# Recalibrated emission-time cost model with shared-port tracking, and the long causal convolution's running sum moved to PSUM

A Trainium2 kernel in Tile, reviewed for correctness before it was run.

## The reference

~~~python
import jax, jax.numpy as jnp
from jax import lax
import numpy as np
D_MODEL = 1024
BATCH = 1
SEQ = 512
DEPTH = 2
DEC_BATCH = 8
DEC_SEQ = 1
PAST_LEN = 4096
PAGE_SIZE = 128
RET_HEADS = 4
RET_WIDTH = D_MODEL // 2
RET_DV = RET_WIDTH // RET_HEADS
RET_DK = RET_DV // 2
CONV_A_WIDTH = D_MODEL // 4
CONV_A_K = 31
CONV_C_WIDTH = D_MODEL - RET_WIDTH - CONV_A_WIDTH
CONV_C_K = 3
MIX_WIDTH = RET_WIDTH + CONV_A_WIDTH + CONV_C_WIDTH
IN_SPLITS = (RET_HEADS * RET_DK, RET_HEADS * RET_DK, RET_WIDTH, RET_WIDTH,
             CONV_A_WIDTH, CONV_A_WIDTH, CONV_C_WIDTH, CONV_C_WIDTH, CONV_C_WIDTH)
IN_WIDTH = sum(IN_SPLITS)
D_FF = ((8 * D_MODEL // 3 + 255) // 256) * 256
RET_CHUNK = 128
ROPE_BASE = 10000.0
EPS = 1e-6
kernel_name = "hybrid_retention_conformer_shortconv_decoder_step"
def _rmsnorm(x, g):
    xf = x.astype(jnp.float32)
    y = xf * lax.rsqrt(jnp.mean(xf * xf, axis=-1, keepdims=True) + EPS)
    return (y * g.astype(jnp.float32)).astype(x.dtype)
def _layernorm(x, g, b):
    xf = x.astype(jnp.float32)
    mu = jnp.mean(xf, axis=-1, keepdims=True)
    var = jnp.mean(jnp.square(xf - mu), axis=-1, keepdims=True)
    y = (xf - mu) * lax.rsqrt(var + EPS)
    return (y * g.astype(jnp.float32) + b.astype(jnp.float32)).astype(x.dtype)
def _rope(x, pos):
    half = x.shape[-1] // 2
    inv = ROPE_BASE ** (-jnp.arange(half, dtype=jnp.float32) / half)
    ang = pos[:, None] * inv[None, :]
    cos = jnp.cos(ang)[None, :, None, :]
    sin = jnp.sin(ang)[None, :, None, :]
    xf = x.astype(jnp.float32)
    x1, x2 = xf[..., :half], xf[..., half:]
    return jnp.concatenate([x1 * cos - x2 * sin, x1 * sin + x2 * cos], axis=-1).astype(x.dtype)
def _retention(q, k, v, s0, chunk):
    B, L, H, DK = q.shape
    DV = v.shape[-1]
    nc = L // chunk
    dt = q.dtype
    log_g = jnp.log(1.0 - jnp.exp2(-5.0 - jnp.arange(H, dtype=jnp.float32)))
    idx = jnp.arange(chunk, dtype=jnp.float32)
    diff = idx[:, None] - idx[None, :]
    dmat = jnp.where(diff[None] >= 0, jnp.exp(jnp.maximum(diff, 0.0)[None] * log_g[:, None, None]), 0.0).astype(dt)
    read_dec = jnp.exp((idx + 1.0)[:, None] * log_g[None, :]).astype(dt)
    upd_dec = jnp.exp((chunk - 1.0 - idx)[:, None] * log_g[None, :]).astype(dt)
    chunk_dec = jnp.exp(chunk * log_g).astype(dt)
    def to_chunks(t):
        return jnp.moveaxis(t.reshape(B, nc, chunk, H, t.shape[-1]), 1, 0)
    def step(s, inp):
        qi, ki, vi = inp
        scores = jnp.einsum('bnhd,bmhd->bhnm', qi, ki) * dmat[None]
        o = (jnp.einsum('bhnm,bmhe->bnhe', scores, vi)
             + jnp.einsum('bnhd,bhde->bnhe', qi, s) * read_dec[None, :, :, None])
        s = (s * chunk_dec[None, :, None, None]
             + jnp.einsum('bmhd,bmhe->bhde', ki * upd_dec[None, :, :, None], vi))
        return s, o
    s_new, o = lax.scan(step, s0, (to_chunks(q), to_chunks(k), to_chunks(v)))
    o = jnp.moveaxis(o, 0, 1).reshape(B, L, H, DV)
    return o, s_new
def _causal_dwconv(x, buf, w):
    K, C = w.shape
    xp = jnp.concatenate([buf, x], axis=1)
    y = lax.conv_general_dilated(xp, w[:, None, :], window_strides=(1,), padding='VALID',
                                 dimension_numbers=('NWC', 'WIO', 'NWC'), feature_group_count=C)
    return y, xp[:, -(K - 1):, :]
def _layer(x, c, s_ret, buf_a, buf_c, pos,
           ada_w, ada_b, g_pre_mix, g_post_mix, g_pre_ffn, g_post_ffn,
           w_in, w_out, ret_gn_g, conv_a_w, conv_a_b, conv_a_ln_g, conv_a_ln_b,
           conv_c_w, ffn_w1, ffn_w3, ffn_w2):
    B, L, _ = x.shape
    mod = jax.nn.silu(c) @ ada_w + ada_b
    sh_m, sc_m, gt_m, sh_f, sc_f, gt_f = [m[:, None, :] for m in jnp.split(mod, 6, axis=-1)]
    h = _rmsnorm(x, g_pre_mix) * (1.0 + sc_m) + sh_m
    proj = h @ w_in
    bounds = np.cumsum(IN_SPLITS)[:-1].tolist()
    q, k, v, g, a_val, a_gate, cb, cc, cx = jnp.split(proj, bounds, axis=-1)
    q = _rope(q.reshape(B, L, RET_HEADS, RET_DK), pos)
    k = _rope(k.reshape(B, L, RET_HEADS, RET_DK), pos) * (RET_DK ** -0.5)
    v = v.reshape(B, L, RET_HEADS, RET_DV)
    chunk = RET_CHUNK if L % RET_CHUNK == 0 else L
    o_ret, s_ret_new = _retention(q, k, v, s_ret, chunk)
    o_ret = _layernorm(o_ret, ret_gn_g.reshape(RET_HEADS, RET_DV), jnp.zeros_like(ret_gn_g).reshape(RET_HEADS, RET_DV))
    o_ret = o_ret.reshape(B, L, RET_WIDTH) * jax.nn.silu(g)
    u = a_val * jax.nn.sigmoid(a_gate)
    ua, buf_a_new = _causal_dwconv(u, buf_a, conv_a_w)
    o_a = jax.nn.silu(_layernorm(ua + conv_a_b, conv_a_ln_g, conv_a_ln_b))
    z = cc * cx
    zc, buf_c_new = _causal_dwconv(z, buf_c, conv_c_w)
    o_c = cb * zc
    mix = jnp.concatenate([o_ret, o_a, o_c], axis=-1) @ w_out
    x = x + gt_m * _rmsnorm(mix, g_post_mix)
    h = _rmsnorm(x, g_pre_ffn) * (1.0 + sc_f) + sh_f
    f = (jax.nn.silu(h @ ffn_w1) * (h @ ffn_w3)) @ ffn_w2
    x = x + gt_f * _rmsnorm(f, g_post_ffn)
    return x, s_ret_new, buf_a_new, buf_c_new
def setup_inputs(seed: int = 0) -> dict:
    key = jax.random.key(seed)
    ks = jax.random.split(key, 24)
    f32 = jnp.float32
    n = lambda k, shape, s: (jax.random.normal(k, shape, f32) * s)
    return {
        "x_prompt": n(ks[0], (BATCH, SEQ, D_MODEL), 1.0),
        "x_sample": n(ks[1], (DEC_BATCH, DEC_SEQ, D_MODEL), 1.0),
        "c_prompt": n(ks[2], (BATCH, D_MODEL), 1.0),
        "c_sample": n(ks[3], (DEC_BATCH, D_MODEL), 1.0),
        "state_ret": n(ks[4], (DEPTH, DEC_BATCH, RET_HEADS, RET_DK, RET_DV), 0.5),
        "state_conv_a": n(ks[5], (DEPTH, DEC_BATCH, CONV_A_K - 1, CONV_A_WIDTH), 0.5),
        "state_conv_c": n(ks[6], (DEPTH, DEC_BATCH, CONV_C_K - 1, CONV_C_WIDTH), 0.5),
        "ada_w": n(ks[7], (DEPTH, D_MODEL, 6 * D_MODEL), 0.5 * D_MODEL ** -0.5),
        "ada_b": n(ks[8], (DEPTH, 6 * D_MODEL), 0.01),
        "norm_pre_mix": 1.0 + n(ks[9], (DEPTH, D_MODEL), 0.05),
        "norm_post_mix": 1.0 + n(ks[10], (DEPTH, D_MODEL), 0.05),
        "norm_pre_ffn": 1.0 + n(ks[11], (DEPTH, D_MODEL), 0.05),
        "norm_post_ffn": 1.0 + n(ks[12], (DEPTH, D_MODEL), 0.05),
        "w_in": n(ks[13], (DEPTH, D_MODEL, IN_WIDTH), D_MODEL ** -0.5),
        "w_out": n(ks[14], (DEPTH, MIX_WIDTH, D_MODEL), MIX_WIDTH ** -0.5),
        "ret_gn_g": 1.0 + n(ks[15], (DEPTH, RET_WIDTH), 0.05),
        "conv_a_w": n(ks[16], (DEPTH, CONV_A_K, CONV_A_WIDTH), CONV_A_K ** -0.5),
        "conv_a_b": n(ks[17], (DEPTH, CONV_A_WIDTH), 0.01),
        "conv_a_ln_g": 1.0 + n(ks[18], (DEPTH, CONV_A_WIDTH), 0.05),
        "conv_a_ln_b": n(ks[19], (DEPTH, CONV_A_WIDTH), 0.01),
        "conv_c_w": n(ks[20], (DEPTH, CONV_C_K, CONV_C_WIDTH), CONV_C_K ** -0.5),
        "ffn_w1": n(ks[21], (DEPTH, D_MODEL, D_FF), D_MODEL ** -0.5),
        "ffn_w3": n(ks[22], (DEPTH, D_MODEL, D_FF), D_MODEL ** -0.5),
        "ffn_w2": n(ks[23], (DEPTH, D_FF, D_MODEL), D_FF ** -0.5),
    }
def reference(x_prompt, x_sample, c_prompt, c_sample, state_ret, state_conv_a, state_conv_c,
              ada_w, ada_b, norm_pre_mix, norm_post_mix, norm_pre_ffn, norm_post_ffn,
              w_in, w_out, ret_gn_g, conv_a_w, conv_a_b, conv_a_ln_g, conv_a_ln_b,
              conv_c_w, ffn_w1, ffn_w3, ffn_w2):
    Bp, Lp, _ = x_prompt.shape
    Ls = x_sample.shape[1]
    dt = x_prompt.dtype
    pos_p = jnp.arange(Lp, dtype=jnp.float32)
    pos_s = PAST_LEN + jnp.arange(Ls, dtype=jnp.float32)
    yp, ys = x_prompt, x_sample
    ret_p, ca_p, cc_p, ret_s, ca_s, cc_s = [], [], [], [], [], []
    for l in range(DEPTH):
        params = (ada_w[l], ada_b[l], norm_pre_mix[l], norm_post_mix[l], norm_pre_ffn[l],
                  norm_post_ffn[l], w_in[l], w_out[l], ret_gn_g[l], conv_a_w[l], conv_a_b[l],
                  conv_a_ln_g[l], conv_a_ln_b[l], conv_c_w[l], ffn_w1[l], ffn_w3[l], ffn_w2[l])
        s0 = jnp.zeros((Bp, RET_HEADS, RET_DK, RET_DV), dt)
        ba0 = jnp.zeros((Bp, CONV_A_K - 1, CONV_A_WIDTH), dt)
        bc0 = jnp.zeros((Bp, CONV_C_K - 1, CONV_C_WIDTH), dt)
        yp, sr, ba, bc = _layer(yp, c_prompt, s0, ba0, bc0, pos_p, *params)
        ret_p.append(sr); ca_p.append(ba); cc_p.append(bc)
        ys, sr, ba, bc = _layer(ys, c_sample, state_ret[l], state_conv_a[l], state_conv_c[l], pos_s, *params)
        ret_s.append(sr); ca_s.append(ba); cc_s.append(bc)
    return (yp, ys, jnp.stack(ret_p), jnp.stack(ca_p), jnp.stack(cc_p),
            jnp.stack(ret_s), jnp.stack(ca_s), jnp.stack(cc_s))
_drawn_inputs = setup_inputs
def setup_inputs(seed=0):
    import zlib
    import numpy as np
    out = dict(_drawn_inputs(seed))
    spreads = {}
    factors = {'norm_post_ffn': 2.734,
     'ret_gn_g': 4.195,
     'conv_a_b': 8.0,
     'conv_a_ln_g': 5.775,
     'conv_a_ln_b': 8.0}
    for name, (base, spread) in spreads.items():
        noise = np.random.default_rng([zlib.crc32(name.encode()), seed]).standard_normal(out[name].shape)
        drawn = base * np.exp(spread * noise) if base else spread * noise
        out[name] = __import__('jax').numpy.asarray(drawn.astype(out[name].dtype))
    for name, factor in factors.items():
        out[name] = (out[name] * factor).astype(out[name].dtype)
    return out
~~~

## The kernel before

This version passed the check below.

Parts that the change does not touch are left out, as marked.

~~~python
import heapq
from contextlib import ExitStack
import concourse.bass as bass
import concourse.tile as tile
from concourse import mybir
from concourse._compat import with_exitstack
F32 = mybir.dt.float32
F32R = mybir.dt.float32r
AF = mybir.ActivationFunctionType
ALU = mybir.AluOpType
AX = mybir.AxisListType
PSUM = bass.MemoryType.PSUM
DEPTH = 2
D = 1024
KT = 8
T = 520
HW = 260
NP_ = 512
NB = 8
NF = 22
EPS = 1e-6
PAR = {}
_o = 0
for _n, _w in (("ada_b", 48), ("g_pre_mix", 8), ("g_post_mix", 8), ("g_pre_ffn", 8), ("g_post_ffn", 8),
               ("gn_g", 4), ("ln_g", 2), ("ln_b", 2), ("ca_b", 2), ("ca_w", 62), ("cc_w", 6)):
    PAR[_n] = (_o, _o + _w)
    _o += _w
NPAR = _o
CON = {}
_o = 0
for _n, _w in (("pick", 32), ("ident", 128), ("cen", 130), ("updec", 4), ("gam", 2), ("gamc", 2), ("mask", 8), ("sgn", 2)):
    CON[_n] = (_o, _o + _w)
    _o += _w
NCON = _o
Q0, K0, V0, G0, AV0, AG0, CB0, CC0, CX0 = 0, 2, 4, 8, 12, 14, 16, 18, 20
class Bg:
    def __init__(self, gen):
        self.gen = gen
        self.done = False
        self.wake = 0.0
class Clock:
    def __init__(self):
        self.now = 0.0
        self.heap = []
        self.seq = 0
        self.free = {"V": 0.0, "S": 0.0, "G": 0.0, "D": 0.0}
        self.tiles = {}
        self.table = None
        self.crit = 0
    def start(self, gen, delay=0.0):
        b = Bg(gen)
        self._push(b, delay)
        return b
    def _push(self, b, delay):
        if isinstance(delay, tuple):
            b.wake = max(self.now, delay[0])
        else:
            b.wake = self.now + (delay or 0.0)
        self.seq += 1
        heapq.heappush(self.heap, (b.wake, self.seq, b))
    def _step(self, b):
        try:
            self._push(b, next(b.gen))
        except StopIteration:
            b.done = True
    def to(self, t):
        while self.heap and self.heap[0][0] <= t:
            w, _, b = heapq.heappop(self.heap)
            self.now = max(self.now, w)
            self._step(b)
        self.now = max(self.now, t)
    def wait(self):
        self.to(max(self.now, self.heap[0][0]))
    def join(self, b):
        while not b.done:
            self.wait()
    @staticmethod
    def span(ap):
        dims = list(ap.ap)
        row = dims[0][0]
        lo = ap.offset % row if row else ap.offset
        return ap.tensor.name, lo, lo + sum(st * (n - 1) for st, n in dims[1:]) + 1
    def ready(self, *aps):
        r = 0.0
        for ap in aps:
            nme, lo, hi = self.span(ap)
            for a, b, t in self.tiles.get(nme, ()):
                if a < hi and lo < b and t > r:
                    r = t
        return r
    def wrote(self, ap, t):
        nme, lo, hi = self.span(ap)
        v = self.tiles.get(nme, ())
        dims = list(ap.ap)[1:]
        parts = [(lo, hi)]
        if len(dims) > 1 and dims[0][1] <= 16:
            inner = sum(st * (n - 1) for st, n in dims[1:]) + 1
            if inner < dims[0][0]:
                parts = [(lo + i * dims[0][0], lo + i * dims[0][0] + inner) for i in range(dims[0][1])]
        for lo, hi in parts:
            v = [e for e in v if not (lo <= e[0] and e[1] <= hi)]
            v.append((lo, hi, t))
        self.tiles[nme] = v
    def at(self, *aps, lead=0.0):
        return (self.ready(*aps) - lead,)
    def idle(self, eng, lead=0.3):
        return (self.free[eng] - lead,)
    def pick(self, ins, costs):
        r = self.ready(*ins)
        return min(costs, key=lambda c: max(self.free[c[0]], r) + c[1])[0]
class Eng:
    COST = {"V": (0.07, 1 / 960), "S": (0.07, 1 / 1200), "G": (0.16, 0.0021)}
    SET = {AF.Silu: 1, AF.Abs_reciprocal_sqrt: 2, AF.Sigmoid: 3}
    def __init__(self, ck, key, eng):
        self.ck, self.key, self.eng = ck, key, eng
    def __getattr__(self, op):
        f = getattr(self.eng, op)
        def call(*args, **kw):
            f(*args, **kw)
            ck, key = self.ck, self.key
            out = kw["out"] if "out" in kw else args[0]
            ins = [v for v in list(args[1:]) + [v for k, v in kw.items() if k != "out"] if hasattr(v, "tensor")]
            c0, c1 = self.COST[key]
            n = 1
            for st, m in list((kw["in_"] if op == "tensor_reduce" else out).ap)[1:]:
                n *= m
            cost = c0 + c1 * n
            if op == "scalar_tensor_tensor":
                cost += 0.06
            if op == "activation":
                t = self.SET.get(kw["func"])
                if t and t != ck.table:
                    ck.table = t
                    cost += 1.28
                if len(ins) > 1:
                    cost += 0.1
            s = max(ck.free[key], ck.ready(*ins) + 0.1)
            ck.free[key] = s + cost
            ck.wrote(out, s + cost)
        return call
@with_exitstack
def hybrid_decoder_kernel(ctx: ExitStack, tc: tile.TileContext, xT, cT, st_ret, st_ca, st_cc, ada0, w0, ada_w, w_in, w_out,
                          w1, w3, w2, par_d, con_d, rope_d, dec_d,
                          yT, o_ret_p, o_ca_p, o_cc_p, o_ret_s, o_ca_s, o_cc_s):
    nc = tc.nc
    PE = nc.tensor
    ck = Clock()
    V, S, G = Eng(ck, "V", nc.vector), Eng(ck, "S", nc.scalar), Eng(ck, "G", nc.gpsimd)
    EN = {"V": V, "G": G}
    at = ck.at
    PL = 0.2
    def atp(*aps):
        return ck.at(*aps, lead=-PL)
    mult, add, sub = ALU.mult, ALU.add, ALU.subtract
    cp = ctx.enter_context(tc.tile_pool(name="cp", bufs=1))
    lp = ctx.enter_context(tc.tile_pool(name="lp", bufs=1))
    sp = ctx.enter_context(tc.tile_pool(name="sp", bufs=1))
    pp = ctx.enter_context(tc.tile_pool(name="pp", bufs=8, space=PSUM))
    ctx.enter_context(tc.manual_schedule())
    uid = [0]
    def nm(s):
        uid[0] += 1
        return f"{s}{uid[0]}"
    def slot(dt=F32, shape=(128, 2, T)):
        return sp.tile(list(shape), dt, tag="s", bufs=22, name=nm("s"))
    def tmp():
        return sp.tile([128, HW], F32, tag="t", bufs=9, name=nm("t"))
    def tmpr():
        return sp.tile([128, HW], F32R, tag="t", bufs=9, name=nm("t"))
    def bank():
        return pp.tile([128, 512], F32, tag="ps", name=nm("ps"))
    tiled = [False]
    def mm(out, lhsT, rhs, start, stop):
        ck.now = max(ck.now, ck.ready(lhsT, rhs) + 0.1)
        PE.matmul(out, lhsT, rhs, start=start, stop=stop, skip_group_check=True)
        m, n = lhsT.free_size(), rhs.free_size()
        if m >= 128 and tiled[0]:
            ck.now += 0.09
        tiled[0] = m < 128
        ck.now += (n / 2400 if rhs.dtype == F32R else n * m / 76800 if m < 128 else max(n / 600, 0.21)) + 0.003
        ck.wrote(out, ck.now)
    def tr(out, in_, n):
        ck.now = max(ck.now, ck.ready(in_) + 0.1)
        PE.transpose(out, in_, ident[:n, :n])
        ck.now += 0.11
        ck.wrote(out, ck.now)
    def dma(out, in_, after=0.0):
        nc.sync.dma_start(out=out, in_=in_)
        t = max(ck.free["D"], after + 1.3, ck.now + 1.3)
        if bass.MemoryType.DRAM not in str(in_.space):
            t = max(t, ck.ready(in_))
        t += max(out.size() * 4 / 360e3, 0.65)
        ck.free["D"] = t
        if bass.MemoryType.DRAM not in str(out.space):
            ck.wrote(out, t + 1.2)
    def either(out, in0, in1, op):
        n = out.free_size()
        e = ck.pick((in0, in1), (("V", 0.07 + n / 960 + (PEN if ck.crit and n > 600 else 0)), ("G", 0.16 + 0.0021 * n)))
        EN[e].tensor_tensor(out=out, in0=in0, in1=in1, op=op)
    cin = tmp()[:, 0:72].rearrange("p (k r) -> p k r", k=KT)
    dma(cin, cT)
    con = cp.tile([128, NCON], F32, name="con")
    par = [cp.tile([128, NPAR], F32, name=f"par{l}") for l in range(DEPTH)]
    X = cp.tile([128, KT, T], F32, name="X")
    def load_x(h, a):
        dma(X[:, a:a + 4, h * HW:(h + 1) * HW], xT[:, a:a + 4, h * HW:(h + 1) * HW])
    load_x(0, 0)
    load_x(0, 4)
    dma(con, con_d)
    dma(par[0], par_d[0])
    def cc(name):
        a, b = CON[name]
        return con[:, a:b]
    ident, cenx = cc("ident"), cc("cen")
    cen = cenx[:, 0:128]
    epsb = cp.tile([128, 1], F32, name="epsb")
    V.memset(epsb, EPS)
    dummy = cp.tile([128, 1], F32, name="dummy")
    sc = cp.tile([128, KT, 32], F32, name="sc")
    V.memset(sc, 0.0)
    S.activation(out=sc[:, :, 0:9], in_=cin, func=AF.Silu)
    one1024 = cp.tile([128, 128], F32, name="one1024")
    G.memset(one1024, 1.0 / 1024)
    one128 = cp.tile([128, 128], F32, name="one128")
    G.memset(one128, 1.0 / 128)
    one256 = cp.tile([128, 128], F32, name="one256")
    G.memset(one256, 1.0 / 256)
    sel = cp.tile([128, 512], F32R, name="sel")
    sel4 = cp.tile([128, 9], F32, name="sel4")
    gb0 = cp.tile([128, KT], F32, name="gb0")
# ... lines 231 to 238 left out
    def make_gneg(l):
        a, b = PAR["g_pre_mix"][0], PAR["ln_g"][1]
        g = cp.tile([128, b - a], F32, name=f"gneg{l}")
# ... lines 242 to 247 left out
    modT = [cp.tile([128, 48, 9], F32, name=f"modT{l}") for l in range(DEPTH)]
    cf = [{n: cp.tile([128, KT, 9], F32, name=f"cf_{n}{l}") for n in ("Bm", "Am", "Bf", "Af")} for l in range(DEPTH)]
    def raw_tile():
        return sp.tile([128, 1024], F32, tag="raw", bufs=3, name=nm("raw"))
    KB = 2
    def ada(l, g, gap):
        ps = None
        for k in range(0, KT, KB):
            ts = []
            for u in range(2 * KB):
                r = slot(F32, (128, 1024))
                c0 = g * 2048 + (u % 2) * 1024
                k1 = k + u // 2
                dma(r, ada_w[l, k1 * 128:(k1 + 1) * 128, c0:c0 + 1024], ck.now)
                ts.append(r)
            yield (max(ck.now + gap, at(*ts)[0]),)
            if ps is None:
                ps = bank()
            for k1 in range(k, k + KB):
                for c in range(4):
# ... lines 268 to 273 left out
        yield atp(msf[:, 0:512])
        pt = bank()
        for b in range(4):
            tr(pt[:, b * 128:(b + 1) * 128], msf[:, b * 128:(b + 1) * 128], 128)
# ... lines 278 to 304 left out
    class SumSq:
# ... lines 306 to 330 left out
        def rstd_last(self, q):
            while self.left:
                yield 0.1
            yield at(*self.a)
            ps = bank()
            mm(ps[:, :HW], one1024, self.a[0], True, False)
            mm(ps[:, :HW], one1024, self.a[1], False, False)
            yield at(q)
            mm(ps[:, :HW], one1024, q, False, True)
            yield at(ps[:, :HW])
            y0, t2 = self.a
            yield from newton(ps[:, :HW], y0, t2)
            self.r = y0
        def rstd(self):
# ... lines 345 to 348 left out
            yield atp(self.a[1])
            ps = bank()
            mm(ps[:, :HW], one1024, self.a[1], True, True)
            yield at(ps[:, :HW])
# ... lines 353 to 355 left out
    def h_tile():
        return sp.tile([128, KT, 2, HW], F32R, tag="hh", bufs=2, name=nm("H"))
# ... lines 358 to 368 left out
    def h_u(l, h, H, r, B, sh0, m):
        n = npr(h)
        c0 = h * HW
        u = tmp()
        V.scalar_tensor_tensor(out=u[:, :n], in0=X[:, m, c0:c0 + n], scalar=cf[l][B][:, m, 0:1], in1=r[:, :n],
                               op0=mult, op1=mult)
        S.activation(out=H[:, m, 0, :n], in_=u[:, :n], func=AF.Identity, bias=modT[l][:, sh0 + m, 0:1])
# ... lines 376 to 380 left out
    def pre_h(l, h, H, r, B, sh0, ok):
        if h == 1:
            h_sample(l, H, r, B, sh0, slice(0, KT))
        def lo(t, u):
            yield at(H[:, t, 0, :npr(h)])
            h_lo(l, h, H, sh0, t, u)
            ok.add(t)
        ck.crit += 1
        for t in range(KT):
            while len(ok) < t - AH:
                yield 0.05
            ck.start(lo(t, h_u(l, h, H, r, B, sh0, t)))
            yield ck.idle("V")
        ck.crit -= 1
    def post_tile(l, h, r, A, Y, m):
        n = npr(h)
        c0 = h * HW
        z = tmp()
        V.scalar_tensor_tensor(out=z[:, :n], in0=Y[:, h, m, :n], scalar=cf[l][A][:, m, 0:1], in1=r[:, :n],
                               op0=mult, op1=mult)
        either(X[:, m, c0:c0 + n], X[:, m, c0:c0 + n], z[:, :n], add)
    def post_sample(l, r, A, Y):
        n = npr(1)
# ... lines 404 to 408 left out
    class Chain:
# ... lines 410 to 413 left out
        def tail(self, ss, q, Y):
# ... lines 415 to 419 left out
            G.tensor_tensor(out=X[:, :, NP_:T], in0=X[:, :, NP_:T], in1=zs, op=add)
            x = lambda m: X[:, m, HW:NP_]
            for e, ms in ((V, (0, 1)), (G, (2,)), (V, (3, 4)), (G, (5,)), (V, (6,)), (V, (7,))):
                z = {m: tmp() for m in ms}
# ... lines 424 to 431 left out
        def run(self, l, h, ss, A, Y, nxt):
# ... lines 433 to 443 left out
            s2 = SumSq()
            ck.crit += 1
            for t in range(KT):
                post_tile(l, h, r, A, Y, t)
                s2.later(X[:, t, cols(h)])
                yield ck.idle("V")
            ck.crit -= 1
            yield from s2.rstd()
            nl, B, sh0 = nxt
            self.H = h_tile()
            yield from pre_h(nl, h, self.H, s2.r, B, sh0, self.ok)
        def need(self, k=KT - 1):
            while k not in self.ok:
                ck.wait()
    specs = []
    def spec(src, n=8, tag="w", eng=None):
        specs.append((src, n, tag, eng or V))
        return len(specs) - 1
    raws, units = {}, {}
    nraw, nunit = [0], [0]
    held = [0]
    def ensure_raw(i, after=0.0):
        while nraw[0] <= min(i, len(specs) - 1):
            src, n, tag, _ = specs[nraw[0]]
            r = raw_tile()
# ... lines 469 to 472 left out
    hht = [None]
    def free_unit(key):
        i = U[key]
        del units[i]
        if specs[i][2] == "w":
            wlive[0] -= 1
    def ensure_unit(i, must=0):
        while nunit[0] <= min(i, len(specs) - 1):
# ... lines 481 to 490 left out
            if tag == "w":
                hi = sp.tile([128, 1024], F32R, tag="w", bufs=8, name=nm("wh"))
                lo = sp.tile([128, 1024], F32R, tag="w", bufs=8, name=nm("wl"))
            elif tag == "s":
                hi, lo = slot(F32R, (128, 1024)), slot(F32R, (128, 1024))
            else:
                e = int(tag[1])
                if e == 0:
                    hht[0] = sp.tile([128, 4, 1024], F32R, tag="hh", bufs=2, name=nm("wq"))
                hi, lo = hht[0][:, 2 * e], hht[0][:, 2 * e + 1]
            def prep(j=j, hi=hi[:, :w], lo=lo[:, :w], raw=raw[:, :w]):
# ... lines 502 to 505 left out
                if j + 3 < held[0]:
                    ensure_raw(j + 3, ck.ready(lo))
            units[j] = (hi, lo, ck.start(prep()))
            nunit[0] += 1
    def mm3(ps, unit, j, hi, lo, first, last, n=HW):
        w = slice(j * 128, (j + 1) * 128)
        ck.to(max(ck.now, ck.ready(unit[0][:, w], unit[1][:, w], hi, lo)))
        mm(ps[:, :n], unit[0][:, w], hi, first, False)
        mm(ps[:, :n], unit[0][:, w], lo, False, False)
        mm(ps[:, :n], unit[1][:, w], hi, False, last)
        ck.to(ck.now)
    def split(dst_hi, dst_lo, src):
        S.copy(out=dst_hi, in_=src)
        V.tensor_tensor(out=dst_lo, in0=src, in1=dst_hi, op=sub)
    class Mixing:
# ... lines 521 to 535 left out
        def begin(self):
# ... lines 537 to 541 left out
                b = s[:, 544:544 + 248].rearrange("p (b k) -> p b k", b=NB)
                self.ba.append(b)
                G.memset(s[:, 0:30], 0.0)
                dma(b[:, :, 0:30], st_ca[l, :, t])
            self.bc = lp.tile([128, 2, NB, 3], F32, tag="bc", name=nm("bc"))
            dma(self.bc[:, :, :, 0:2], st_cc[l])
            self.st["ua"] = slot()
        def begin_qk(self):
            self.rope = slot()
            dma(self.rope, rope_d)
        def begin_ret(self):
            self.dec = slot(F32, (128, 1040))
            dma(self.dec[:, 0:768], dec_d)
        def conv_part(self, b, pb, u, w):
            for i, j in enumerate(range(25, 31)):
                p = pb[:, i % 2, 0:NP_] if i else b
                S.activation(out=p, in_=u[:, j:j + NP_], func=AF.Copy, scale=w(j))
                if i:
                    yield at(p)
                    G.tensor_tensor(out=b, in0=b, in1=p, op=add)
                yield max(ck.idle("S", 0.0), ck.idle("G", 1.0))
        def conv_a(self):
            l = self.l
            ua = self.st["ua"]
            cb, pb = slot(), slot()
            for t in range(2):
                w = lambda j: pr(l, "ca_w", t * 31 + j)
                a = ua[:, t, 0:NP_]
                u = self.ut[t]
                V.tensor_scalar(out=a, in0=u[:, 0:NP_], scalar1=w(0), scalar2=pr(l, "ca_b", t), op0=mult, op1=add)
                dma(o_ca_p[l, :, t], u[:, 512:542])
                dma(o_ca_s[l, :, t], self.ba[t][:, :, 1:31])
                yield ck.idle("V", 0.0)
                part = ck.start(self.conv_part(cb[:, t, 0:NP_], pb, u, w))
                for j in range(1, 25):
                    V.scalar_tensor_tensor(out=a, in0=u[:, j:j + NP_], scalar=w(j), in1=a, op0=mult, op1=add)
                    yield ck.idle("V", 0.0)
                while not part.done:
                    yield 0.3
                yield at(cb[:, t, 0:NP_])
                V.tensor_tensor(out=a, in0=a, in1=cb[:, t, 0:NP_], op=add)
                pd = tmp()
                pd3 = pd[:, 0:248].rearrange("p (b k) -> p b k", b=NB)
                wv = pr(l, "ca_w")[:, t * 31:(t + 1) * 31]
                V.tensor_tensor(out=pd3, in0=self.ba[t], in1=wv.unsqueeze(1).to_broadcast([128, NB, 31]), op=mult)
                V.tensor_reduce(out=ua[:, t, NP_:T], in_=pd3, axis=AX.X, op=add)
                V.tensor_scalar(out=ua[:, t, NP_:T], in0=ua[:, t, NP_:T], scalar1=pr(l, "ca_b", t),
                                scalar2=None, op0=add)
                if t == 0:
                    while "u1" not in self.st:
                        yield 0.5
                yield 1.0
            for h in range(2):
                cs = cols(h)
                d = ua[:, :, cs]
                s = tmp()
                either(s, d[:, 0], d[:, 1], add)
                yield atp(s)
                ps = bank()
                mm(ps[:, :HW], one256, s, True, True)
                yield at(ps[:, :HW])
                V.tensor_tensor(out=d, in0=d, in1=ps[:, :HW].unsqueeze(1).to_broadcast([128, 2, HW]), op=sub)
                yield at(d)
                q0, q1 = tmp(), tmp()
                S.activation(out=q0, in_=d[:, 0], func=AF.Square)
                S.activation(out=q1, in_=d[:, 1], func=AF.Square)
                yield at(q0, q1)
                either(q0, q0, q1, add)
                yield atp(q0)
                pv = bank()
                mm(pv[:, :HW], one256, q0, True, True)
                yield at(pv[:, :HW])
# ... lines 614 to 639 left out
        def ret(self):
            l, st = self.l, self.st
            while "qn" not in st or "kn" not in st:
                yield 0.5
            yield at(st["qn"], st["kn"])
# ... lines 645 to 648 left out
            ks = lp.tile([64, 2, 128], F32R, tag="ks", name=nm("ks"))
            vs = lp.tile([64, 2, 128], F32R, tag="vs", name=nm("vs"))
            qb = lp.tile([128, 2, 2 * NB, 2], F32, tag="qb", name=nm("qb"))
# ... lines 652 to 664 left out
            for c in range(4):
                cs = slice(c * 128, (c + 1) * 128)
                ps = bank()
                for hp in range(2):
                    tr(ps[:, hp * 128:(hp + 1) * 128], kn[:, hp, cs], 128)
# ... lines 670 to 672 left out
                yield ck.idle("V")
            ps = bank()
            for hp in range(2):
                for j in range(2):
# ... lines 677 to 688 left out
            for hp in range(2):
                pj = [bank(), bank()]
                for c in range(4):
                    cs = slice(c * 128, (c + 1) * 128)
                    for j in range(2):
                        mm(pj[j][:, cs], kn[64 * j:64 * j + 64, hp, cs], qn[64 * j:64 * j + 64, hp, cs], True, True)
                for j in range(2):
# ... lines 696 to 699 left out
                    yield ck.idle("V")
            while "v" not in st or "vdone" not in st:
                yield 0.5
            vv = st["v"]
            yield at(*vv)
            vt = [slot(F32, (128, 2, 4, 130)), slot(F32, (128, 2, 4, 130))]
            for c in range(4):
                cs = slice(c * 128, (c + 1) * 128)
                ps = bank()
                for h in range(4):
                    tr(ps[:, h * 128:(h + 1) * 128], vv[h // 2][:, h % 2, cs], 128)
# ... lines 711 to 723 left out
            yield atp(vb)
            ps = bank()
            for h in range(4):
                hp, j = divmod(h, 2)
# ... lines 728 to 736 left out
            for c in range(4):
                ps = bank()
                for hp in range(2):
                    for j in range(2):
# ... lines 741 to 759 left out
            for hp in range(2):
                pj = [bank(), bank()]
                for c in range(4):
                    cs = slice(c * 128, (c + 1) * 128)
                    for j in range(2):
                        mm(pj[j][:, cs], vt[c // 2][:, c % 2, 2 * hp + j, 0:128], sT[hp][:, j, cs], True, c == 0)
                    for j in range(2 if c else 0):
                        r = slice(64 * j, 64 * j + 64)
                        mm(pj[j][:, cs], Sc[r, c - 1, hp, 0:128], qd[r, hp, cs], False, True)
                    if c % 2:
                        yield 0.01
# ... lines 771 to 775 left out
            yield atp(*sq)
            pv = bank()
            for h in range(4):
                mm(pv[32 * h:32 * h + 32, :], one128[:, 0:32], sq[h // 2][:, h % 2, 0:NP_], True, True)
# ... lines 780 to 790 left out
            for h in range(4):
                ps = bank()
                mm(ps, sel[:, h * 128:(h + 1) * 128], rr[:, 1, 0:NP_], True, True)
                yield at(ps)
# ... lines 795 to 797 left out
            SS = [slot(F32, (128, NB, 128)) for _ in range(2)]
            for hp in range(2):
                dma(SS[hp], st_ret[l, :, hp])
            for hp in range(2):
# ... lines 802 to 805 left out
                for b2 in range(2):
                    ps = bank()
                    mm(ps, ks[:, hp, :], bd[:64, b2 * 4:b2 * 4 + 4, :].rearrange("p b d -> p (b d)"), True, True)
                    yield at(ps)
# ... lines 810 to 813 left out
            yield atp(*SS)
            po = bank()
            for hp in range(2):
                for b2 in range(2):
# ... lines 818 to 823 left out
            yield atp(w[:, 0, 0:512])
            po = bank()
            p0 = CON["pick"][0]
            for b in range(4):
                mm(po[:, b * 64:b * 64 + 64], w[:, 0, b * 128:b * 128 + 128], con[:, p0 + b * 8:p0 + b * 8 + 64], True, True)
# ... lines 829 to 832 left out
            yield atp(os[:, 0:32])
            pd = bank()
            mm(pd[:, 0:32], cen, os[:, 0:32], True, True)
            yield at(pd[:, 0:32])
            S.activation(out=os[:, 32:64], in_=pd[:, 0:32], func=AF.Square)
            yield atp(os[:, 32:64])
            pv = bank()
            mm(pv[:, 0:32], one128, os[:, 32:64], True, True)
            yield at(pv[:, 0:32])
# ... lines 842 to 846 left out
            yield 0.5
            while "gdone" not in st:
                yield 0.5
            for h in range(4):
# ... lines 851 to 862 left out
        def done(self, m, h, ps):
# ... lines 864 to 866 left out
            cs = cols(h)
            c0 = h * HW
            if AG0 <= m < AG0 + 2:
                s = tmp()
                S.activation(out=s, in_=p, func=AF.Sigmoid)
                sg[m - AG0, h] = s
            elif AV0 <= m < AV0 + 2:
                t = m - AV0
                s = sg.pop((t, h))
                V.tensor_tensor(out=self.ut[t][:, 30 + c0:30 + c0 + n], in0=ps[:, :n], in1=s[:, :n], op=mult)
                if h == 1:
                    V.tensor_tensor(out=self.ba[t][:, :, 30], in0=ps[:, n:HW], in1=s[:, n:HW], op=mult)
# ... lines 879 to 881 left out
            elif m < V0:
                w, i = ("q", m) if m < K0 else ("k", m - K0)
                if w not in st:
                    st[w] = slot()
                S.copy(out=st[w][:, i, cs], in_=p)
                if i == 1 and h == 1:
                    self.go(self.rope_job(w))
            elif m < G0:
                i = m - V0
                if i == 0 and h == 0 and "v" not in st:
                    st["v"] = [slot(), slot()]
                if i == 0 and h == 1:
# ... lines 894 to 910 left out
            elif m >= CC0:
                t = m - CC0
                if t == 0 and h == 0:
                    st["z"] = slot()
                    st["zc"] = slot()
                    G.memset(st["z"][:, :, 0:2], 0.0)
                s = sg.pop(("x", t, h))
                z, bc = st["z"], self.bc
                V.tensor_tensor(out=z[:, t, 2 + c0:2 + c0 + n], in0=ps[:, :n], in1=s[:, :n], op=mult)
                if h == 1:
                    V.tensor_tensor(out=bc[:, t, :, 2], in0=ps[:, n:HW], in1=s[:, n:HW], op=mult)
                    w = lambda j: pr(l, "cc_w", t * 3 + j)
                    a, asm = st["zc"][:, t, 0:NP_], st["zc"][:, t, NP_:T]
                    V.tensor_scalar(out=a, in0=z[:, t, 0:NP_], scalar1=w(0), scalar2=None, op0=mult)
                    V.tensor_scalar(out=asm, in0=bc[:, t, :, 0], scalar1=w(0), scalar2=None, op0=mult)
                    for j in range(1, 3):
                        V.scalar_tensor_tensor(out=a, in0=z[:, t, j:j + NP_], scalar=w(j), in1=a, op0=mult, op1=add)
                        V.scalar_tensor_tensor(out=asm, in0=bc[:, t, :, j], scalar=w(j), in1=asm, op0=mult, op1=add)
                    dma(o_cc_p[l, :, t], z[:, t, 512:514])
                    dma(o_cc_s[l, :, t], bc[:, t, :, 1:3])
            else:
                t = m - CB0
                o = tmp()
                V.tensor_tensor(out=o, in0=p, in1=st["zc"][:, t, cs], op=mult)
                self.go(self.oc(t, h, o))
    ORDER = [AG0, AV0, AG0 + 1, AV0 + 1, Q0, Q0 + 1, K0, K0 + 1, V0, V0 + 1, V0 + 2, V0 + 3,
             G0, G0 + 1, G0 + 2, G0 + 3, CX0, CC0, CX0 + 1, CC0 + 1, CB0, CB0 + 1]
    OO1 = ORDER[4:12] + ORDER[0:4] + ORDER[12:]
    PEN = 2.0
    AH = 1
    ORDERS = [ORDER[4:10] + ORDER[0:4] + ORDER[10:], OO1]
    NE = 6
    MR = 5
    W2A = 3
    WLAG = 8
    FLAG = 4
    FS = (0, 1, 2, 7)
    KGRP = 3
    def y_tile():
        return sp.tile([128, 2, KT, HW], F32, tag="hh", bufs=2, name=nm("Y"))
    def evac_y(Y, ss, m, h, ps):
        if m == KT - 1:
            ss.later(q=ss.square(ps[:, :HW]))
            S.copy(out=Y[:, h, m, :], in_=ps[:, :HW])
        else:
            S.copy(out=Y[:, h, m, :], in_=ps[:, :HW])
            ss.later(q=ss.square(ps[:, :HW]))
    def y_last(Y, m, ps):
        n, c = npr(1), cf[DEPTH - 1]["Af"]
        S.activation(out=Y[:, 1, m, :n], in_=ps[:, :n], func=AF.Identity, scale=c[:, m, 0:1])
        V.tensor_tensor(out=Y[:, 1, m, n:HW], in0=ps[:, n:HW], in1=c[:, m, 1:9], op=mult)
    U = {}
    for l in range(DEPTH):
        for i, m in enumerate(ORDERS[l]):
            early = l and i < WLAG
            U["in", l, i] = spec(w_in[l, m], tag="s" if (early and i >= 4) or (l == 0 and 4 <= i < NE) else "w")
        for m in range(KT):
            U["out", l, m] = spec(w_out[l, m], tag="w" if m < 4 else "s")
# ... lines 969 to 972 left out
        for m in range(KT):
            for u in range(3):
                n = min(8, NF - 8 * u)
                U["w2", l, m, u] = spec(w2[l, m, :, u * 1024:u * 1024 + n * 128], n=n,
                                        tag=f"q{u}" if m == 6 and u < 2 else "w")
        if l < DEPTH - 1:
            for u in range(3):
                n = min(8, NF - 8 * u)
                U["w2", l, KT, u] = spec(w2[l, MR, :, u * 1024:u * 1024 + n * 128], n=n)
    def unit(key, ahead=2):
        i = U[key]
        ensure_unit(i)
        ensure_unit(i + ahead, i)
# ... lines 986 to 990 left out
    H1 = sp.tile([128, KT, 2, HW + 2], F32R, tag="hh", bufs=2, name="H1")
    H = [H0, H1[:, :, :, 0:HW]]
    rs, XR, HP, modok = [None, None], [], [], set()
    okp, ok = set(), [set(), set()]
    bias = cp.tile([128, NE], F32, name="bias")
# ... lines 996 to 1003 left out
    for i in range(NE):
        if i < 4:
            wlive[0] += 1
            t = [sp.tile([128, 1024], F32R, tag="w", bufs=8, name=nm("w0")) for _ in range(2)]
# ... lines 1008 to 1021 left out
    def loader():
        for op in SEQ.split():
            w, m = op[0], int(op[1:] or 0)
            if w == "x":
                load_x(1, 0)
# ... lines 1027 to 1032 left out
            elif w == "r":
                held[0] = m
                ensure_raw(min(nunit[0] + 3, held[0]) - 1)
            else:
                t = []
# ... lines 1038 to 1045 left out
    def ada_piece(w, m, ts):
        yield at(*ts)
        ps = bank()
        n = len(ts) * 128
        for k in range(KT):
            r = 32 * (k % 4)
# ... lines 1052 to 1057 left out
        yield atp(ms[:, 0:n])
        for e in range(len(ts)):
            mm(ps[:, 256 + 9 * e:265 + 9 * e], ms[:, e * 128:e * 128 + 128], sel4, True, True)
        if w:
# ... lines 1062 to 1069 left out
    def plain():
        while rs[0] is None:
            yield 0.2
        for m in range(KT):
# ... lines 1074 to 1078 left out
            yield ck.idle("V")
            while (1, m) not in modok:
                yield 0.1
            ck.start(plain_tile(m, HP[m // 2][:, m % 2]))
# ... lines 1083 to 1088 left out
    def full():
        while rs[1] is None or len(XR) < 2:
            yield 0.2
        n = npr(1)
# ... lines 1093 to 1104 left out
        for q in range(4):
            while (0, q) not in modok:
                yield 0.1
            yield from full_pair(q, us)
# ... lines 1109 to 1137 left out
    LD = 3.0
    PM = 4
    SEQ = 'm0 w0 m1 w1 m2 w2 m3 w3 m4 w4 m5 w5 m6 w6 m7 w7 x s0 s1 s2 s3 r999'
    NW = 5
    wb = bank()
    wt = slot(F32R)
    V.tensor_copy(out=wt[:, 0, 0:256], in_=one1024[:, 0:1].to_broadcast([128, 256]))
    def warm(n):
        for _ in range(n):
            mm(wb[:, 0:256], wt[:, 0, 0:128], wt[:, 0, 0:256], True, True)
            if ck.now < 8.0:
                ck.now += 0.107
    ars_table()
    def gneg0():
# ... lines 1152 to 1163 left out
    while accs:
        while nunit[0] < min(NE + 2, nraw[0]) and (specs[nunit[0]][2] != "w" or wlive[0] < 4):
            ensure_unit(nunit[0], -1)
        best = None
        for e in accs[:NW]:
            i, h, k, ps = e
            if (i, k // 2) in wok and k in (ok[1] if h else okp):
                if best is None or k < best[2]:
                    best = e
        if best is None:
            warm(1)
            ck.to(ck.now)
            continue
        i, h, k, ps = best
        if ps is None:
            ps = best[3] = bank()
        if h:
            hh = H1
# ... lines 1182 to 1186 left out
        if best[2] == KT:
# ... lines 1188 to 1198 left out
            mixer.done(m, h, ps)
    while len(ok[0]) < KT:
        ck.wait()
    mixer.begin()
# ... lines 1203 to 1211 left out
    def layer(l, H, mixer, chains):
        hneed = (lambda h, k: chains[h].need(k)) if chains else (lambda h, k: None)
        def hx(h):
            return chains[h].H if chains else H[h]
        GK = (1, 3, 5)
        def w_in_group(js, h):
            ORDER = ORDERS[l]
            if any(ORDER[i] == Q0 for i in js) and h == 0:
                mixer.begin_qk()
            if l and ORDER[js[0]] == AG0 and h == 0:
                mixer.begin()
            pss = [bank() for _ in js]
            us = [unit(("in", l, i), 0 if len(js) > 1 else 2) for i in js]
            for k in range(KT):
                hneed(h, k)
                if len(js) > 1 and k in GK:
                    ensure_unit(U["in", l, js[-1]] + 1 + GK.index(k), 0)
                for ps, u in zip(pss, us):
# ... lines 1230 to 1250 left out
        Y = y_tile()
        ars_table()
        ch = []
        for h in range(2):
            ss = SumSq()
            for m in range(KT):
                ps = bank()
                u = unit(("out", l, m), 3 if h == 0 else (7 if m >= 4 else 10 - m))
                for i, k in enumerate(korder):
# ... lines 1260 to 1264 left out
        F = {}
# ... lines 1266 to 1276 left out
        for js, h in jobs:
            for i in js:
                if i not in F:
                    F[i] = slot(F32R)
            acc = [(w, i, bank()) for i in js for w in ("w1", "w3")]
            sf = {}
            def fin(w, i, ps):
# ... lines 1284 to 1292 left out
            def get(w, i):
                u = unit((w, l, i), (2 if i >= FLAG or h else (1 if i >= 2 else 0)))
                if h and i < FLAG:
                    ensure_unit(U["w3", l, FLAG], 0)
# ... lines 1297 to 1319 left out
        Y = y_tile()
# ... lines 1321 to 1363 left out
_OUTS = [("yT", (128, KT, T)), ("o_ret_p", (DEPTH, 128, 256)), ("o_ca_p", (DEPTH, 128, 2, 30)),
         ("o_cc_p", (DEPTH, 128, 2, 2)), ("o_ret_s", (DEPTH, 128, 2, NB, 128)), ("o_ca_s", (DEPTH, 128, 2, NB, 30)),
         ("o_cc_s", (DEPTH, 128, 2, NB, 2))]
def _constants():
# ... lines 1368 to 1382 left out
    put("mask", np.tile(np.eye(8, dtype=f) * scale, (8, 1)))
# ... lines 1384 to 1400 left out
    rope = np.stack([np.tile(np.cos(ang).astype(f), (4, 1)), np.tile(np.sin(ang).astype(f), (4, 1))], 1)
    return con, np.ascontiguousarray(rope), dec
def kernel(**inputs):
# ... lines 1404 to 1407 left out
    L = DEPTH
# ... lines 1409 to 1447 left out
    for name, v in ins.items():
        v = np.ascontiguousarray(v)
        arrays[f"in_{name}_dram"] = v
        args.append(nc.dram_tensor(f"in_{name}_dram", v.shape, mybir.dt.from_np(v.dtype), kind="ExternalInput").ap())
    for name, shape in _OUTS:
        args.append(nc.dram_tensor(f"{name}_dram", shape, F32, kind="ExternalOutput").ap())
# ... lines 1454 to 1467 left out
~~~

## The change

The kernel fixes its instruction order by simulating engine times while it is traced. This change refits those costs per operation. It records intervals in which VectorE and GpSimd hold their shared SBUF port, and it lets `either` choose an engine by predicted finish time with a bias `GP` against GpSimd. The 31-tap convolution now keeps its VectorE running sum in a PSUM bank, so that each tap has only one SBUF tensor input and no longer contends with GpSimd. The finished sum is written to `ua` together with the partial sum from ScalarE and GpSimd.

~~~diff
--- before.py
+++ after.py
@@ -43,8 +43,9 @@
         self.now = 0.0
         self.heap = []
         self.seq = 0
         self.free = {"V": 0.0, "S": 0.0, "G": 0.0, "D": 0.0}
+        self.port = {"V": [], "G": []}
         self.tiles = {}
         self.table = None
         self.crit = 0
     def start(self, gen, delay=0.0):
@@ -104,39 +105,55 @@
     def at(self, *aps, lead=0.0):
         return (self.ready(*aps) - lead,)
     def idle(self, eng, lead=0.3):
         return (self.free[eng] - lead,)
-    def pick(self, ins, costs):
-        r = self.ready(*ins)
-        return min(costs, key=lambda c: max(self.free[c[0]], r) + c[1])[0]
+def in_psum(ap):
+    return bass.MemoryType.PSUM in str(ap.space)
 class Eng:
-    COST = {"V": (0.07, 1 / 960), "S": (0.07, 1 / 1200), "G": (0.16, 0.0021)}
     SET = {AF.Silu: 1, AF.Abs_reciprocal_sqrt: 2, AF.Sigmoid: 3}
     def __init__(self, ck, key, eng):
         self.ck, self.key, self.eng = ck, key, eng
+    @staticmethod
+    def cost(key, op, n, psum, extra=0):
+        if key == "V":
+            if op in ("tensor_scalar", "tensor_copy") and not psum:
+                return 0.27 + n / 1920
+            return (0.2 if op == "scalar_tensor_tensor" else 0.155) + n / 960
+        if key == "S":
+            return 0.18 + n / 1200 + (0.1 if extra else 0.0)
+        return (0.4 if op == "tensor_tensor" else 0.25) + n * 0.00196
+    def start(self, ins, op):
+        ck, key = self.ck, self.key
+        s = max(ck.free[key], ck.ready(*ins) + 0.1)
+        sb = [x for x in ins if not in_psum(x)]
+        port = key == "G" and sb or key == "V" and (
+            len([x for x in sb if x.free_size() > 1 or op == "tensor_tensor"]) > 1
+            or op in ("tensor_scalar", "tensor_copy") and len(sb) == len(ins) and sb)
+        if port:
+            for a, b in ck.port["G" if key == "V" else "V"]:
+                if a <= s < b:
+                    s = b
+        return s, bool(port)
     def __getattr__(self, op):
         f = getattr(self.eng, op)
         def call(*args, **kw):
             f(*args, **kw)
             ck, key = self.ck, self.key
             out = kw["out"] if "out" in kw else args[0]
             ins = [v for v in list(args[1:]) + [v for k, v in kw.items() if k != "out"] if hasattr(v, "tensor")]
-            c0, c1 = self.COST[key]
             n = 1
             for st, m in list((kw["in_"] if op == "tensor_reduce" else out).ap)[1:]:
                 n *= m
-            cost = c0 + c1 * n
-            if op == "scalar_tensor_tensor":
-                cost += 0.06
+            cost = self.cost(key, op, n, any(in_psum(x) for x in ins), len(ins) > 1)
             if op == "activation":
                 t = self.SET.get(kw["func"])
                 if t and t != ck.table:
                     ck.table = t
                     cost += 1.28
-                if len(ins) > 1:
-                    cost += 0.1
-            s = max(ck.free[key], ck.ready(*ins) + 0.1)
+            s, port = self.start(ins, op)
             ck.free[key] = s + cost
+            if port:
+                ck.port[key] = ck.port[key][-40:] + [(s, s + cost)]
             ck.wrote(out, s + cost)
         return call
 @with_exitstack
 def hybrid_decoder_kernel(ctx: ExitStack, tc: tile.TileContext, xT, cT, st_ret, st_ca, st_cc, ada0, w0, ada_w, w_in, w_out,
@@ -176,9 +193,9 @@
         m, n = lhsT.free_size(), rhs.free_size()
         if m >= 128 and tiled[0]:
             ck.now += 0.09
         tiled[0] = m < 128
-        ck.now += (n / 2400 if rhs.dtype == F32R else n * m / 76800 if m < 128 else max(n / 600, 0.21)) + 0.003
+        ck.now += (n * 0.000458 if rhs.dtype == F32R else n * m / 76800 if m < 128 else max(n / 600, 0.21)) + 0.003
         ck.wrote(out, ck.now)
     def tr(out, in_, n):
         ck.now = max(ck.now, ck.ready(in_) + 0.1)
         PE.transpose(out, in_, ident[:n, :n])
@@ -194,9 +211,17 @@
         if bass.MemoryType.DRAM not in str(out.space):
             ck.wrote(out, t + 1.2)
     def either(out, in0, in1, op):
         n = out.free_size()
-        e = ck.pick((in0, in1), (("V", 0.07 + n / 960 + (PEN if ck.crit and n > 600 else 0)), ("G", 0.16 + 0.0021 * n)))
+        psum = in_psum(in0) or in_psum(in1)
+        end = {}
+        for e in ("V",) if psum else ("V", "G"):
+            s, port = EN[e].start((in0, in1), "tensor_tensor")
+            end[e] = s + EN[e].cost(e, "tensor_tensor", n, psum)
+        end["V"] += PEN if ck.crit and n > 600 else 0
+        if "G" in end and ck.free["V"] > ck.now:
+            end["G"] += GP * EN["G"].cost("G", "tensor_tensor", n, False)
+        e = min(end, key=lambda k: end[k])
         EN[e].tensor_tensor(out=out, in0=in0, in1=in1, op=op)
     cin = tmp()[:, 0:72].rearrange("p (k r) -> p k r", k=KT)
     dma(cin, cT)
     con = cp.tile([128, NCON], F32, name="con")
@@ -565,9 +590,9 @@
             ua = self.st["ua"]
             cb, pb = slot(), slot()
             for t in range(2):
                 w = lambda j: pr(l, "ca_w", t * 31 + j)
-                a = ua[:, t, 0:NP_]
+                a = bank()
                 u = self.ut[t]
                 V.tensor_scalar(out=a, in0=u[:, 0:NP_], scalar1=w(0), scalar2=pr(l, "ca_b", t), op0=mult, op1=add)
                 dma(o_ca_p[l, :, t], u[:, 512:542])
                 dma(o_ca_s[l, :, t], self.ba[t][:, :, 1:31])
@@ -578,9 +603,9 @@
                     yield ck.idle("V", 0.0)
                 while not part.done:
                     yield 0.3
                 yield at(cb[:, t, 0:NP_])
-                V.tensor_tensor(out=a, in0=a, in1=cb[:, t, 0:NP_], op=add)
+                V.tensor_tensor(out=ua[:, t, 0:NP_], in0=a, in1=cb[:, t, 0:NP_], op=add)
                 pd = tmp()
                 pd3 = pd[:, 0:248].rearrange("p (b k) -> p b k", b=NB)
                 wv = pr(l, "ca_w")[:, t * 31:(t + 1) * 31]
                 V.tensor_tensor(out=pd3, in0=self.ba[t], in1=wv.unsqueeze(1).to_broadcast([128, NB, 31]), op=mult)
@@ -936,8 +961,9 @@
     ORDER = [AG0, AV0, AG0 + 1, AV0 + 1, Q0, Q0 + 1, K0, K0 + 1, V0, V0 + 1, V0 + 2, V0 + 3,
              G0, G0 + 1, G0 + 2, G0 + 3, CX0, CC0, CX0 + 1, CC0 + 1, CB0, CB0 + 1]
     OO1 = ORDER[4:12] + ORDER[0:4] + ORDER[12:]
     PEN = 2.0
+    GP = 0.5
     AH = 1
     ORDERS = [ORDER[4:10] + ORDER[0:4] + ORDER[10:], OO1]
     NE = 6
     MR = 5
~~~

## The check

The check is the build for the chip, then a run in the instruction-level simulator with its race detector on. The run must end, and the outputs must be finite and agree with the reference within bounds. The ways it can end:

A. it passes
B. a data race: two accesses to the same memory (SBUF, PSUM or DRAM) that nothing orders, a PSUM bank conflict among them
C. a semaphore race: a wait that different increments can meet, or an increment or clear that is not ordered with a wait and can change what the wait sees
D. deadlock or hang: instructions wait on each other for ever, whether the build finds the cycle, the simulator stops, or the run times out
E. NaN or inf turns up in an output or on the way
F. wrong values: finite, but they differ from the reference by more than the check allows
G. a read of memory that was never written or still holds another tile's data, or an access out of bounds
H. the build refuses the kernel: no space, an operand or instruction that the hardware rules do not allow, or a check of the builder such as low-precision accumulation
I. the chip stops the program with an error

## The review, before the run

**Convolution accumulator.** `a = bank()` gives `[128, 512]` F32, exactly `NP_` columns and one bank. The first access is `V.tensor_scalar(out=a, ...)`, which writes all 512 columns, so no tap reads unwritten PSUM.

The taps `j = 1..24` read `u[:, j:j + NP_]` from SBUF and `in1=a` from PSUM, and write `a`. The closing add reads `a` and `cb`. Every instruction has at most one PSUM tensor input, which the Trainium skill's PSUM page requires of VectorE, and the write dtype is four bytes. Only VectorE touches this bank while the tile lives. Tile orders the in-place chain and the later reuse of the slot.

**Written-bits.** VectorE writes do not change them. The visible matmul groups on fresh banks begin with `start=True`, so engine-written data left in a reused bank cannot be accumulated onto.

**`ua`.** Its prompt columns are now written once per `t`, at the end, after `while not part.done` closes the `cb` producer. The sample columns still come from `tensor_reduce` and the bias add. The layer norm starts after both trips of `t`, so all 2 x 520 columns exist. The first write of `ua` now comes later, which only shortens its hold on a slot. The order of additions is unchanged: taps 0 to 24, then `cb`.

**PSUM bank count.** The pool has 8 banks, and this one now lives for 25 VectorE instructions, about 18 us at 0.73 us each.
- `conv_a` needs AG/AV output. In `ORDERS[0]` those sit after the first six units, so the opening phase (`NW` = 5 accumulators plus `wb`) does not overlap it.
- In layer 0 the estimated live set is: conv 1, current projection 1 to 2, retention 2 to 3 (`pj` plus one), background `ada` 1. That is 5 to 7.
- In layer 1 the three-bank group appears to come first, before AV exists.
- The FFN's four-bank sets follow the output projection, which needs `o_a`, so the conv bank is gone by then.

While the traced live set stays at 8 or below, trace order is itself a feasible order.

**Other slots.** The new costs change the interleaving of every generator. Tag `s` has 22 buffers and `F` alone takes `NF = 22`. Tag `t` has 9, `hh` has 2, `w` has 8. A background job that drifts past a phase boundary could block the in-order sync queue or VectorE for ever. Modelled PE and most VectorE work get slower while DMA costs are unchanged. That tends to finish `ada` earlier relative to the main line, which is the harmless direction. This is still not proven from the visible text, and it deserves the least trust.

**Ordering by flags.** The visible handoffs use state, not time: `part.done`, `"u1" not in self.st`, `ok`, `gdone`, `vdone`. A changed clock moves instructions but does not let these reads be traced before their writes.

**Python paths.**
- `in_psum` uses `.space`, already used in `dma` on tiles and slices. `free_size()` is already used on both in `mm`.
- An empty `ins` (memset) gives `port` false.
- `Eng.start` and `Eng.cost` collide with no engine operation used here.
- `GP` is read lazily and defined beside `PEN`. The visible setup before it never steps a generator that calls `either`.
- The removed `ck.pick` and `COST` have no other visible user.

**`either`.** Elementwise results are the same on either engine. PSUM inputs are now restricted to VectorE, which is stricter than before.

**Races and semaphores.** Tile generates all of them, and no manual wait is added. In `conv_part`, GpSimd touches only `cb` and `pb` in SBUF.

Chances: A 68%, B 2%, C 1%, D 19%, E 1%, F 2%, G 2%, H 4%, I 1%.

Forecast: A

## The result

The version passed the check. It also gave the right result on a Trainium2 chip.

## Why

**The running sum in PSUM.** `a = bank()` yields `[128, 512]` F32, which is `NP_` = 512 columns and exactly 2 KiB per partition, one whole bank. No other tile shares that bank, and only VectorE touches it while it lives.

`V.tensor_scalar(out=a, ...)` writes all 512 columns first. The 24 taps and the closing add then read it on the same engine, and Tile orders the chain. A narrower first write would have left unwritten columns for tap 1 to read.

**One PSUM input per instruction.** Each tap reads `u` from SBUF and `in1=a` from PSUM. The closing add reads `a` and `cb`, and `cb` is still a `slot()`. Had `cb` moved to a bank as well, that add would have had two PSUM tensor inputs. The Trainium skill (PSUM — Partial Sum Buffer) says the second is then read as zeros without an error. The GpSimd adds into `b` would also have become illegal.

**The result returns to `ua`.** The first convolution edit needs the second. With the sum in a bank, the closing add must name `out=ua[:, t, 0:NP_]`. Leaving `out=a` there would have left the prompt columns of `ua` unwritten, and the layer norm reads them through `d = ua[:, :, cs]`.

**The partial sum is complete.** `while not part.done` keeps the closing add from being traced until all five GpSimd adds into `cb` have been traced. Without it, whatever adds were still untraced would be missing from the result: finite but wrong. This handoff is a flag, so the refitted clock cannot break it.

**Bank reuse.** VectorE leaves the written-bits alone, so the bank passes on whatever bits it had. The visible matmul groups start with a true `start` on their first matmul, for example `mm(ps[:, :HW], one256, s, True, True)`. A group that opened with false could have added onto the old sum.

**Engine choice.** `for e in ("V",) if psum else ("V", "G")` keeps PSUM inputs of `either` off GpSimd. `Eng.start` only computes, so calling it from `either` for both engines reserves nothing. The port interval is recorded only in `call`, after the instruction is emitted. For a `memset`, `ins` is empty and no port is recorded.

**The changed order.** New costs move the point at which each generator runs, and so the order of instructions and slot claims. The visible handoffs wait on state: `"u1" not in self.st`, `ok`, `gdone`, `vdone`. At those handoffs data order therefore survives. Whether 8 banks, 22 `s` slots and 9 `t` slots suffice depends on the order actually emitted. The passing run shows that this order neither deadlocks nor races.

**Not settled.** The run does not show how many banks or slots were live at the peak. It shows no timing, so it does not say whether the new costs are closer to the chip or whether the kernel got faster. No run isolates the clock change from the convolution change. The slips named above were not run.

## On a chip

For correctness little is left open here, because the result states that this version was also right on a Trainium2 chip. What a simulator pass leaves open is whether moving the sum to PSUM really relieves GpSimd: the Trainium skill (SBUF — State Buffer) says a VectorE instruction with two SBUF inputs contends with a GpSimd instruction that reads SBUF, but no timing is shown. No run shown measures the fitted constants in `Eng.cost` against the chip.

## The review in hindsight

The forecast of A was right. Three steps supported it: the full-width first write of `a`, at most one PSUM tensor input in every tap and in the closing add, and handoffs that wait on state instead of time.

Two steps were looser than they read. "The first write of `ua` now comes later, which only shortens its hold on a slot" skipped a risk. A slot is taken at the first write, so `ua` now claims after `cb` and `pb` and after whatever other generators wrote during the chain. A later claim can find the tag full. The visible order of `tensor_scalar`, `conv_part` and the closing add shows the changed claim order.

The bank's life was also understated. There are 26 VectorE instructions on it: one `tensor_scalar`, 24 taps and the closing add. Each tap yields, so other VectorE work can run between them, and the closing add also waits for `part.done`. The figure of about 18 us is therefore a lower bound in the model's own terms. Neither point changed the outcome, and the 19% on D covered both.

## What to carry to other kernels

When an accumulator moves from SBUF to PSUM, check that the first write covers the whole tile, that each VectorE instruction keeps at most one PSUM tensor input, that GpSimd never touches it, and that the final instruction writes the result back where readers expect it. When a change alters a trace-time cost model, list every handoff and see whether it waits on state or on modelled time. Count pool slots again from the first writes, because moving a tile's first write can change the order in which it claims its slot.
